# A change to a kernel

A Trainium2 kernel in Tile. Each change is traced through the code before it is run; then its result is given, and at the end why.

## The inputs

From the reference program:

~~~python
D_MODEL = 2048
BATCH = 1
SEQ = 256
DEPTH = 1
N_BRANCH = 4
BRANCH_W = D_MODEL // 4
FOX_HEADS = 8
FOX_HD = BRANCH_W // FOX_HEADS
Q_BLOCK = 128
CONV_W = BRANCH_W
CONV_K = 31
GLA_HEADS = 4
GLA_DK = BRANCH_W // 2
GLA_DV = BRANCH_W
GLA_HK = GLA_DK // GLA_HEADS
GLA_HV = GLA_DV // GLA_HEADS
GLA_RANK = 16
GLA_TEMP = 16.0
GLA_CHUNK = 16
POOL_GROUPS = 4
POOL_GW = BRANCH_W // POOL_GROUPS
POOL_WINDOWS = (2, 4, 8, 16)
D_FF = 5632
FFN_K = 3
EPS = 1e-6
IN_SIZES = (BRANCH_W, BRANCH_W, BRANCH_W, FOX_HEADS,
            2 * CONV_W,
            GLA_DK, GLA_DK, GLA_DV, GLA_RANK, GLA_DV,
            BRANCH_W,
            N_BRANCH * D_MODEL)
D_IN = sum(IN_SIZES)
kernel_name = "hybrid_fox_conformer_gla_pool_block"
_first_inputs = setup_inputs
_narrow_inputs = setup_inputs
~~~

The reference program's inputs, by name, type and shape:

~~~text
x: float32 [1, 256, 2048]
norm1_g: float32 [1, 2048]
w_in: float32 [1, 2048, 12824]
fox_fb: float32 [1, 8]
fox_qg: float32 [1, 64]
fox_kg: float32 [1, 64]
conv_dw: float32 [1, 31, 512]
conv_db: float32 [1, 512]
conv_ln_g: float32 [1, 512]
conv_ln_b: float32 [1, 512]
gla_wa: float32 [1, 16, 256]
gla_ba: float32 [1, 256]
gla_og: float32 [1, 512]
pool_w: float32 [1, 4, 128, 128]
pool_scale: float32 [1, 512]
gate_b: float32 [1, 8192]
w_branch: float32 [1, 4, 512, 2048]
w_out: float32 [1, 2048, 2048]
norm2_g: float32 [1, 2048]
ffn_up: float32 [1, 2048, 11264]
ffn_dw: float32 [1, 3, 11264]
ffn_db: float32 [1, 11264]
ffn_down: float32 [1, 5632, 2048]
~~~

## The kernel

This version passes the check below.

~~~python
from contextlib import ExitStack
import numpy as np
import concourse.bass as bass
import concourse.tile as tile
from concourse import mybir
from concourse._compat import with_exitstack
F32 = mybir.dt.float32
F32R = mybir.dt.float32r
U8 = mybir.dt.uint8
AF = mybir.ActivationFunctionType
ALU = mybir.AluOpType
AX = mybir.AxisListType
PSUM = bass.MemoryType.PSUM
P = 128
S = 256
NT = 2
D = 2048
KT = D // P
BW = 512
NB = 4
DFF = 5632
NPAIR = DFF // BW
FH, FD = 8, 64
GH = 4
CK = 31
EPS = 1e-6
C_FOX, W_FOX = 0, 1544
C_CZ = 1544
C_GQ, C_GK = 2568, 2824
C_GV, W_GLA = 3080, 1040
C_PZ = 4120
C_GT = 4632
LEVELS = (64, 32, 16, 8, 4, 2, 1)
NEG = -1e30
LOAD = 4 * BW
WR = 3
DOWN = (3, 3, 2, 3)
WINDOWS = (2, 4, 8, 16)
K_ID = 0
K_T = 128
K_TLO = K_T + 7 * 128
K_TUP = K_TLO + 128
K_M = K_TUP + 128
K_CB = K_M + 7 * 128
K_RC = K_CB + 256
K_SEL = K_RC + 64
K_MS = K_SEL + 1024
K_ALL = K_MS + 2
PAD = 32
V_N2 = 0
V_PS = V_N2 + 16
V_OG = V_PS + 4
V_LG = V_OG + 4
V_LB = V_LG + 4
V_CB = V_LB + 4
V_QG = V_CB + 4
V_KG = V_QG + 1
V_CW = V_KG + 1
V_FW = V_CW + 4 * CK
V_FB = V_FW + 3 * 88
V_ALL = V_FB + 88
VEC = dict(n2=V_N2, ps=V_PS, og=V_OG, lg=V_LG, lb=V_LB, cb=V_CB, qg=V_QG, kg=V_KG, cw=V_CW, fw=V_FW, fb=V_FB)
def shape_constants():
    c = np.zeros((P, K_ALL), np.float32)
    u = np.arange(P)[:, None]
    t = np.arange(P)[None, :]
    c[:, K_ID : K_ID + P] = u == t
    for i, h in enumerate(LEVELS):
        same = u // h == t // h
        up = (t // h) % 2 == 1
        c[:, K_T + i * P : K_T + (i + 1) * P] = same & np.where(up, u <= t, u > t)
        c[:, K_M + i * P : K_M + (i + 1) * P] = (u // (2 * h) == t // (2 * h)) & ((u // h) % 2 == 0) & up
    c[:, K_TLO : K_TLO + P] = u > t
    c[:, K_TUP : K_TUP + P] = u <= t
    c[:, K_CB + P : K_CB + 2 * P] = np.where(t <= u, 0.0, NEG)
    for g, w in enumerate(WINDOWS):
        c[:, K_RC + 16 * g : K_RC + 16 * (g + 1)] = 1.0 / np.minimum(np.arange(16) + 1, w)
    for h in range(FH):
        for r in (h, FH + h):
            r += 64 * (h % 2)
            c[r, K_SEL + h * P : K_SEL + (h + 1) * P] = 1.0
    for b in (0, 64):
        c[b : b + 8, K_MS + 1] = 1.0
        c[b + 8 : b + 16, K_MS] = 1.0
        c[b + 8 : b + 16, K_MS + 1] = -1.0
    return c
@with_exitstack
def layer(ctx, tc, a):
    nc = tc.nc
    V, A, T = nc.vector, nc.scalar, nc.tensor
    w_in = a["w_in"][0]
    w_out = a["w_out"][0]
    w_branch = a["w_branch"][0]
    ffn_up = a["ffn_up"][0]
    ffn_down = a["ffn_down"][0]
    cst = ctx.enter_context(tc.tile_pool(name="cst", bufs=1))
    ident = cst.tile([P, P], F32, name="ident")
    ones = cst.tile([P, P], F32, name="ones")
    warm = cst.tile([P, 1], F32, name="warm")
    vecT = cst.tile([P, V_ALL], F32, name="vecT")
    rstd = cst.tile([P, NT], F32, name="rstd")
    tri = cst.tile([P, P], F32, name="tri")
    rc = cst.tile([P, 64], F32, name="rc")
    cst.tile([P, PAD // 4], F32, name="pad")
    wp = ctx.enter_context(tc.tile_pool(name="wp", bufs=3))
    ap_ = ctx.enter_context(tc.tile_pool(name="act", bufs=4))
    accp = ctx.enter_context(tc.tile_pool(name="accp", bufs=4, space=PSUM))
    tpp = ctx.enter_context(tc.tile_pool(name="tpp", bufs=2, space=PSUM))
    mxp = ctx.enter_context(tc.tile_pool(name="mxp", bufs=2, space=PSUM))
    V.memset(ones, 1.0)
    A.activation(warm, ones[:, 0:1], AF.Sqrt)
    pw_ = mxp.tile([P, 512], F32, name="mx")
    for _ in range(12):
        T.matmul(pw_[:, :P], ones, ones, start=True, stop=True)
    bg = []
    credit = [0.0]
    def pump(ns):
        credit[0] += ns
        while bg and credit[0] > 0:
            try:
                credit[0] -= next(bg[0])
            except StopIteration:
                bg.pop(0)
        if not bg:
            credit[0] = 0.0
    later = []
    def step(ns):
        if later:
            f = later.pop(0)
            if f is not None:
                f()
        else:
            pump(ns)
    def flush():
        while later:
            step(0)
    def drain():
        while bg:
            for _ in bg[0]:
                pass
            bg.pop(0)
        credit[0] = 0.0
    def wtile(name, dt, ks, n, size, bufs=None):
        w = wp.tile([P, size], dt, name=name, bufs=bufs)
        return w[:, : ks * BW].rearrange("p (j n) -> p j n", j=ks)[:, :, :n]
    def units(src, c0, n, sizes, loads):
        k0 = have = 0
        loads = list(loads)
        for ks in sizes:
            if k0 == have:
                m = loads.pop(0)
                raw = wtile("wr", F32, m, n, LOAD, WR)
                nc.sync.dma_start(
                    out=raw,
                    in_=src[k0 * P : (k0 + m) * P, c0 : c0 + n].rearrange("(j p) n -> p j n", p=P),
                )
                base, have = k0, k0 + m
            part = raw[:, k0 - base : k0 - base + ks]
            hi = wtile("wh", F32R, ks, n, 2 * BW)
            A.copy(out=hi, in_=part)
            lo = wtile("wl", F32R, ks, n, 2 * BW)
            V.tensor_tensor(out=lo, in0=part, in1=hi.bitcast(F32), op=ALU.subtract)
            yield k0, hi, lo
            k0 += ks
    def product(src, c0, n, stat, sizes=None, loads=None, tail=False):
        nk = len(stat)
        acc = [accp.tile([P, 512], F32, name="acc") for _ in range(NT)]
        for k0, hi, lo in units(src, c0, n, sizes or [2] * (nk // 2), loads or [4] * (nk // 4)):
            ks = hi.shape[1]
            for ts in ((0,), (1,)) if tail and k0 + ks == nk else ((0, 1),):
                for j in range(ks):
                    xh, xl = stat[k0 + j]
                    for t in ts:
                        s = slice(t * P, (t + 1) * P)
                        o = acc[t][:, :n]
                        T.matmul(o, xh[:, s], hi[:, j], start=(k0 + j == 0), stop=False)
                        T.matmul(o, xl[:, s], hi[:, j], start=False, stop=False)
                for j in range(ks):
                    xh, _ = stat[k0 + j]
                    for t in ts:
                        s = slice(t * P, (t + 1) * P)
                        T.matmul(
                            acc[t][:, :n], xh[:, s], lo[:, j], start=False, stop=(k0 + j == nk - 1)
                        )
            step(1200.0)
        return acc
    def rsqrt(pool, ssq, n, scale, tag):
        v = pool.tile([P, n], F32, name=tag + "v", tag=tag + "v")
        V.tensor_scalar(v, ssq, scale, EPS, ALU.mult, ALU.add)
        r = pool.tile([P, n], F32, name=tag + "r", tag=tag + "r")
        A.activation(r, v, AF.Sqrt)
        V.reciprocal(out=r, in_=r)
        e = pool.tile([P, n], F32, name=tag + "e", tag=tag + "e")
        V.tensor_tensor(out=e, in0=v, in1=r, op=ALU.mult)
        V.tensor_tensor(out=e, in0=e, in1=r, op=ALU.mult)
        V.tensor_scalar(e, e, -0.5, 1.5, ALU.mult, ALU.add)
        V.tensor_tensor(out=r, in0=r, in1=e, op=ALU.mult)
        return r
    def split_out(hi, lo, src, scale=None):
        if scale is None:
            A.copy(out=hi, in_=src)
            V.tensor_tensor(out=lo, in0=src, in1=hi.bitcast(F32), op=ALU.subtract)
        else:
            A.activation(hi, src, AF.Identity, scale=scale)
            V.scalar_tensor_tensor(
                out=lo, in0=src, scalar=scale, in1=hi.bitcast(F32), op0=ALU.mult, op1=ALU.subtract
            )
    def act_tiles():
        return (
            ap_.tile([P, 4, S], F32R, name="ah", tag="ah"),
            ap_.tile([P, 4, S], F32R, name="al", tag="al"),
        )
    def transposed(get, scales=None, tiles=None):
        hi, lo = tiles or act_tiles()
        for b in range(2):
            pt = tpp.tile([P, 2, S], F32, name="pt")
            for i in range(2):
                for t in range(NT):
                    T.transpose(pt[:, i, t * P : (t + 1) * P], get(t, 2 * b + i), ident)
            if scales is None:
                split_out(hi[:, 2 * b : 2 * b + 2], lo[:, 2 * b : 2 * b + 2], pt)
            else:
                for i in range(2):
                    split_out(hi[:, 2 * b + i], lo[:, 2 * b + i], pt[:, i], scales[2 * b + i])
        return hi, lo
    def stationary(pairs):
        return [(hi[:, j], lo[:, j]) for hi, lo in pairs for j in range(4)]
    with ExitStack() as ph1:
        op_ = ph1.enter_context(tc.tile_pool(name="op", bufs=2))
        p1 = ph1.enter_context(tc.tile_pool(name="p1", bufs=1))
        gp = ph1.enter_context(tc.tile_pool(name="gp", bufs=5))
        y = p1.tile([P, NT, D], F32, name="y")
        n1g = p1.tile([P, 16], F32, name="n1g")
        A.dma_start(out=n1g, in_=a["n1T"])
        hT = [act_tiles() for _ in range(4)]
        hS = stationary(hT)
        xts = [gp.tile([P, 4, S], F32, name="gt") for _ in range(4)]
        sqs = p1.tile([P, 4, S], F32, name="sqs")
        def load_x(*halves):
            for c in halves:
                nc.sync.dma_start(
                    out=xts[c // 2][:, 2 * (c % 2) : 2 * (c % 2) + 2],
                    in_=a["xT"][:, 2 * c * S : (2 * c + 2) * S].rearrange("p (c t) -> p c t", t=S),
                )
        def make_h(*blocks):
            for c in blocks:
                q, i = c // 4, c % 4
                split_out(hT[q][0][:, i], hT[q][1][:, i], xts[q][:, i], n1g[:, c : c + 1])
        def make_ssq(q):
            if q == 0:
                A.activation(sqs, xts[q], AF.Square)
            else:
                sq = gp.tile([P, 4, S], F32, name="gt")
                A.activation(sq, xts[q], AF.Square)
                V.tensor_tensor(out=sqs, in0=sqs, in1=sq, op=ALU.add)
        def make_rstd():
            sx = p1.tile([P, S], F32, name="sqx")
            V.tensor_reduce(out=sx, in_=sqs.rearrange("p c t -> p t c"), axis=AX.X, op=ALU.add)
            ps = mxp.tile([P, 512], F32, name="mx")
            for t in range(NT):
                T.matmul(ps[:, t : t + 1], sx[:, t * P : (t + 1) * P], ones[:, 0:1], start=True, stop=True)
            V.tensor_copy(out=rstd, in_=rsqrt(p1, ps[:, 0:NT], NT, 1.0 / D, "x"))
        def vec(name, i=0):
            return vecT[:, VEC[name] + i : VEC[name] + i + 1]
        def o_tiles():
            return (
                op_.tile([P, 4, S], F32R, name="oh", tag="oh"),
                op_.tile([P, 4, S], F32R, name="ol", tag="ol"),
            )
        def z_scaled(dst, acc, n=BW):
            for t in range(NT):
                A.activation(dst[:, t], acc[t][:, :n], AF.Identity, scale=rstd[:, t : t + 1])
        def z_tok(dst, c0, w, n):
            for b0 in range(0, w, n):
                m = min(n, w - b0)
                z_scaled(dst[:, :, b0 : b0 + m], product(w_in, c0 + b0, m, hS), m)
        def transposed_to(outs, src):
            def half(b):
                pt = tpp.tile([P, 2, S], F32, name="pt")
                for i in range(2):
                    for t in range(NT):
                        c = 2 * b + i
                        T.transpose(
                            pt[:, i, t * P : (t + 1) * P], src[:, t, c * P : (c + 1) * P], ident
                        )
                outs[b](pt)
            later.extend([None, lambda: half(0), lambda: half(1)])
        def gates(n):
            out = []
            for d in range(4):
                bias = gp.tile([P, BW], F32, name="gb", tag="gb", bufs=3)
                col = n * D + d * BW
                nc.sync.dma_start(
                    out=bias, in_=a["gate_b"][0:1, col : col + BW].partition_broadcast(P)
                )
                acc = product(w_in, C_GT + col, BW, hS)
                g = gp.tile([P, NT, BW], F32, name="gt")
                for t in range(NT):
                    V.scalar_tensor_tensor(
                        out=g[:, t], in0=acc[t], scalar=rstd[:, t : t + 1], in1=bias,
                        op0=ALU.mult, op1=ALU.add,
                    )
                A.activation(g, g, AF.Sigmoid)
                out.append(g)
            return out
        def branch(n, g, oT, first=False, done=None):
            st = stationary([oT])
            for d in range(4):
                acc = product(w_branch[n], d * BW, BW, st)
                for t in range(NT):
                    yd = y[:, t, d * BW : (d + 1) * BW]
                    if first:
                        V.tensor_tensor(out=yd, in0=acc[t], in1=g[d][:, t], op=ALU.mult)
                    else:
                        V.tensor_tensor(out=g[d][:, t], in0=acc[t], in1=g[d][:, t], op=ALU.mult)
                        V.tensor_tensor(out=yd, in0=yd, in1=g[d][:, t], op=ALU.add)
                if done is not None:
                    done(d)
        def bcast(ap, dim, n):
            ap = ap.unsqueeze(dim)
            shape = list(ap.shape)
            shape[dim] = n
            return ap.to_broadcast(shape)
        def pool_branch(pp, pw, sA, oT):
            s0, s1 = sA
            sm = pp.tile([P, 4, S], F32, name="pmix")
            for g in range(4):
                src, dst = (s0, s1)
                for i in range(g + 1):
                    sh = 1 << i
                    V.tensor_tensor(
                        out=dst[:, 16:], in0=src[:, g, 16:] if i == 0 else src[:, 16:],
                        in1=src[:, g, 16 - sh : 16 + S - sh] if i == 0 else src[:, 16 - sh : 16 + S - sh],
                        op=ALU.add,
                    )
                    src, dst = dst, (s1 if dst is not s1 else pool_tmp)
                    yield 340
                V.tensor_tensor(
                    out=sm[:, g, 0:16], in0=src[:, 16:32], in1=rc[:, 16 * g : 16 * g + 16], op=ALU.mult
                )
                V.tensor_tensor(
                    out=sm[:, g, 0:16], in0=sm[:, g, 0:16], in1=s0[:, g, 16:32], op=ALU.subtract
                )
                V.scalar_tensor_tensor(
                    out=sm[:, g, 16:], in0=src[:, 32:], scalar=1.0 / WINDOWS[g], in1=s0[:, g, 32:],
                    op0=ALU.mult, op1=ALU.subtract,
                )
                yield 600
            yield 2600
            for g in range(4):
                pm = mxp.tile([P, 512], F32, name="mx")
                T.matmul(pm[:, :S], pw[:, g], sm[:, g], start=True, stop=True)
                split_out(oT[0][:, g], oT[1][:, g], pm[:, :S], vec("ps", g))
                yield 1300
        def conv_branch(pp, up, oT):
            acc = pp.tile([P, 4, S], F32, name="cacc")
            for j in range(CK):
                for c in range(4):
                    if j == 0:
                        V.tensor_scalar(
                            acc[:, c], up[:, c, 0:S], vec("cw", c), vec("cb", c), ALU.mult, ALU.add
                        )
                    else:
                        V.scalar_tensor_tensor(
                            out=acc[:, c], in0=up[:, c, j : j + S], scalar=vec("cw", 4 * j + c),
                            in1=acc[:, c], op0=ALU.mult, op1=ALU.add,
                        )
                    yield 340
            nrm = pp.tile([P, NT, BW], F32, name="cnrm")
            for t in range(NT):
                pt = mxp.tile([P, 512], F32, name="mx")
                for c in range(4):
                    T.transpose(pt[:, c * P : (c + 1) * P], acc[:, c, t * P : (t + 1) * P], ident)
                st = pp.tile([P, 6], F32, name="cst6", bufs=2)
                V.bn_stats(out=st, in_=pt)
                mv = pp.tile([P, 2], F32, name="cmv", bufs=2)
                V.bn_aggr(out=mv, in_=st)
                r = rsqrt(pp, mv[:, 1:2], 1, 1.0, f"cv{t}")
                V.tensor_scalar(nrm[:, t], pt, mv[:, 0:1], r, ALU.subtract, ALU.mult)
                yield 2000
            for b in range(2):
                pt = mxp.tile([P, 512], F32, name="mx")
                ov = pp.tile([P, 2, S], F32, name="cov", bufs=2)
                for i in range(2):
                    c = 2 * b + i
                    for t in range(NT):
                        T.transpose(
                            pt[:, i * S + t * P : i * S + (t + 1) * P],
                            nrm[:, t, c * P : (c + 1) * P], ident,
                        )
                    A.activation(
                        ov[:, i], pt[:, i * S : (i + 1) * S], AF.Silu, bias=vec("lb", c), scale=vec("lg", c)
                    )
                split_out(oT[0][:, 2 * b : 2 * b + 2], oT[1][:, 2 * b : 2 * b + 2], ov)
                yield 700
        def logsig(pp, src, n, tag):
            e = pp.tile([P, n], F32, name=tag + "e")
            A.activation(e, src, AF.Abs)
            A.activation(e, e, AF.Exp, scale=-1.0)
            A.activation(e, e, AF.Ln, bias=1.0)
            return e
        def gla_branch(pp, zc, gqT, gkT, tms, msk, wab, oT):
            aug = pp.tile([32, S], F32, name="aug")
            V.memset(aug, 1.0)
            pa = mxp.tile([P, 512], F32, name="mx")
            for t in range(NT):
                T.transpose(pa[:16, t * P : (t + 1) * P], zc[:, t, 512:528], ident)
            V.tensor_copy(out=aug[0:16], in_=pa[:16, :S])
            lh = pp.tile([P, NT, 256], F32R, name="lh")
            ll = pp.tile([P, NT, 256], F32R, name="ll")
            pl = mxp.tile([P, 512], F32, name="mx")
            for t in range(NT):
                T.matmul(
                    pl[:, t * 256 : (t + 1) * 256], aug[0:17, t * P : (t + 1) * P], wab[0:17],
                    start=True, stop=True,
                )
            e = logsig(pp, pl, 512, "gl")
            la = pp.tile([P, 512], F32, name="la")
            V.tensor_scalar(la, pl, 0.0, 1.0 / 16.0, ALU.min, ALU.mult)
            V.scalar_tensor_tensor(
                out=la, in0=e, scalar=-1.0 / 16.0, in1=la, op0=ALU.mult, op1=ALU.add
            )
            split_out(lh.rearrange("p t d -> p (t d)"), ll.rearrange("p t d -> p (t d)"), la)
            yield 5200
            sr = pp.tile([P, NT, BW], F32, name="sr")
            A.activation(sr, zc[:, :, 528:1040], AF.Sigmoid)
            V.tensor_tensor(out=sr, in0=sr, in1=zc[:, :, 528:1040], op=ALU.mult)
            yield 1100
            go = pp.tile([P, NT, BW], F32, name="go")
            gss = pp.tile([P, NT * GH], F32, name="gss")
            X = pp.tile([P, 2, NT, 8, P], F32, name="gx")
            for dt in range(2):
                ds = slice(dt * P, (dt + 1) * P)
                for t in range(NT):
                    for b in range(2):
                        px = mxp.tile([P, 512], F32, name="mx")
                        if b == 0:
                            parts = ((px, tms[:, 0:512]),)
                        else:
                            parts = (
                                (px[:, 0:384], tms[:, 512:896]),
                                (px[:, 384:512], tms[:, 896 + t * P : 896 + (t + 1) * P]),
                            )
                        for o, m in parts:
                            T.matmul(o, lh[:, t, ds], m, start=True, stop=False)
                            T.matmul(o, ll[:, t, ds], m, start=False, stop=True)
                        A.activation(
                            X[:, dt, t, 4 * b : 4 * b + 4].rearrange("p l s -> p (l s)"), px, AF.Exp
                        )
                        yield 700
            for li, h in enumerate(LEVELS):
                xv = X[:, :, :, li].rearrange("p d t (b u h) -> p (d t) b u h", u=2, h=h)
                for u_, src in ((1, gqT), (0, gkT)):
                    sv = src.rearrange("p d (t b u h) -> p (d t) b u h", t=NT, u=2, h=h)
                    V.tensor_tensor(
                        out=xv[:, :, :, u_], in0=xv[:, :, :, u_], in1=sv[:, :, :, u_], op=ALU.mult
                    )
                yield 700
            for t, src in ((0, gkT), (1, gqT)):
                V.tensor_tensor(
                    out=X[:, :, t, 7], in0=X[:, :, t, 7], in1=src[:, :, t * P : (t + 1) * P], op=ALU.mult
                )
            yield 700
            at = pp.tile([P, 2, 4, P], F32, name="at")
            ao = pp.tile([P, 2, 2, P], F32, name="ao")
            for li in (7, 0, 1, 2, 3, 4, 5, 6):
                pss = [mxp.tile([P, 512], F32, name="mx") for _ in range(2)]
                for dt in range(2):
                    for t in range(NT):
                        for h in range(2):
                            hs = slice(h * 64, (h + 1) * 64)
                            q = 2 * dt + t
                            if li == 7:
                                l_, r_ = (x[hs, dt, t * P : (t + 1) * P] for x in (gkT, gqT))
                            else:
                                l_ = r_ = X[hs, dt, t, li]
                            T.matmul(pss[h][:, q * P : (q + 1) * P], l_, r_, start=True, stop=True)
                for h in range(2):
                    pv_ = pss[h].rearrange("p (q s) -> p q s", q=4)
                    if li == 7:
                        V.tensor_tensor(out=at[:, h], in0=pv_, in1=bcast(ident, 1, 4), op=ALU.mult)
                    else:
                        V.copy_predicated(at[:, h], bcast(msk[:, li * P : (li + 1) * P], 1, 4), pv_)
                yield 1300
            for h in range(2):
                hs = slice(h * 64, (h + 1) * 64)
                ps = mxp.tile([P, 512], F32, name="mx")
                for dt in range(2):
                    T.matmul(
                        ps[:, dt * P : (dt + 1) * P], X[hs, dt, 0, 7], X[hs, dt, 1, 7], start=True, stop=True
                    )
                A.copy(out=ao[:, h], in_=ps[:, :256].rearrange("p (d s) -> p d s", d=2))
            for dt in range(2):
                po = mxp.tile([P, 512], F32, name="mx")
                for t in range(NT):
                    for h in range(2):
                        c = (2 * dt + h) * P
                        o = po[:, (2 * t + h) * P : (2 * t + h + 1) * P]
                        if t == 1:
                            T.matmul(o, ao[:, h, dt], zc[:, 0, c : c + P], start=True, stop=False)
                        T.matmul(o, at[:, h, 2 * dt + t], zc[:, t, c : c + P], start=(t == 0), stop=True)
                for t in range(NT):
                    for h in range(2):
                        q = GH * t + 2 * dt + h
                        A.activation(
                            go[:, t, (2 * dt + h) * P : (2 * dt + h + 1) * P],
                            po[:, (2 * t + h) * P : (2 * t + h + 1) * P],
                            AF.Square, accum_out=gss[:, q : q + 1],
                        )
                A.copy(
                    out=go[:, :, dt * 256 : (dt + 1) * 256], in_=po.rearrange("p (t c) -> p t c", t=NT)
                )
                yield 100
            r = rsqrt(pp, gss, NT * GH, 1.0 / P, "gr")
            for t in range(NT):
                gv = go[:, t].rearrange("p (h d) -> p h d", h=GH)
                V.tensor_tensor(
                    out=gv, in0=gv, in1=bcast(r[:, t * GH : (t + 1) * GH], 2, P), op=ALU.mult
                )
            V.tensor_tensor(out=go, in0=go, in1=sr, op=ALU.mult)
            yield 3000
            yield from o_transposed(go, oT, [vec("og", c) for c in range(4)])
        def o_transposed(src, oT, scales=None):
            for b in range(2):
                pt = mxp.tile([P, 512], F32, name="mx")
                for i in range(2):
                    for t in range(NT):
                        c = 2 * b + i
                        T.transpose(
                            pt[:, i * S + t * P : i * S + (t + 1) * P],
                            src[:, t, c * P : (c + 1) * P], ident,
                        )
                if scales is None:
                    split_out(
                        oT[0][:, 2 * b : 2 * b + 2], oT[1][:, 2 * b : 2 * b + 2],
                        pt.rearrange("p (i s) -> p i s", i=2),
                    )
                else:
                    for i in range(2):
                        c = 2 * b + i
                        split_out(oT[0][:, c], oT[1][:, c], pt[:, i * S : (i + 1) * S], scales[c])
                yield 700
        def fox_branch(pp, za, fb, sel, cb, msel, oT):
            rq = pp.tile([P, NT * 16], F32, name="fss")
            for t in range(NT):
                sq = pp.tile([P, 1024], F32, name="fsq")
                A.activation(sq, za[:, t, 0:1024], AF.Square)
                V.tensor_reduce(
                    out=rq[:, t * 16 : (t + 1) * 16], in_=sq.rearrange("p (h d) -> p h d", d=FD),
                    axis=AX.X, op=ALU.add,
                )
                yield 1200
            r = rsqrt(pp, rq, NT * 16, 1.0 / FD, "fr")
            for t in range(NT):
                zv = za[:, t, 0:1024].rearrange("p (h d) -> p h d", d=FD)
                V.tensor_tensor(
                    out=zv, in0=zv, in1=bcast(r[:, t * 16 : (t + 1) * 16], 2, FD), op=ALU.mult
                )
                yield 1200
            qs = pp.tile([P, 1], F32, name="fqs")
            V.tensor_scalar(qs, vec("qg"), vec("kg"), FD**-0.5, ALU.mult, ALU.mult)
            qkT = pp.tile([P, 4, 2, S], F32, name="fqk")
            for pr in range(4):
                pt = mxp.tile([P, 512], F32, name="mx")
                for i in range(2):
                    for t in range(NT):
                        T.transpose(
                            pt[:, i * S + t * P : i * S + (t + 1) * P],
                            za[:, t, i * 512 + pr * P : i * 512 + (pr + 1) * P], ident,
                        )
                A.activation(qkT[:, pr, 0], pt[:, 0:S], AF.Identity, scale=qs)
                V.tensor_copy(out=qkT[:, pr, 1], in_=pt[:, S : 2 * S])
                yield 340
            lf = pp.tile([P, NT, 8], F32, name="flf")
            for t in range(NT):
                V.tensor_tensor(out=lf[:, t], in0=za[:, t, 1536:1544], in1=fb, op=ALU.add)
            lff = lf.rearrange("p t h -> p (t h)")
            e = logsig(pp, lff, 16, "fl")
            V.tensor_scalar(lff, lff, 0.0, None, ALU.min)
            V.tensor_tensor(out=lff, in0=lff, in1=e, op=ALU.subtract)
            nlf = pp.tile([P, NT, P], F32, name="fnl")
            V.memset(nlf, 0.0)
            for i in (0, 8, 64, 72):
                V.tensor_scalar(nlf[:, :, i : i + 8], lf, -1.0, None, ALU.mult)
            yield 900
            pc = mxp.tile([P, 512], F32, name="mx")
            for t in range(NT):
                o = pc[:, 8 * t : 8 * t + 8]
                if t:
                    T.matmul(o, ones, lf[:, 0], start=True, stop=False)
                T.matmul(o, tri, lf[:, t], start=(t == 0), stop=True)
            ct = pp.tile([P, NT * 8], F32, name="fct")
            V.tensor_copy(out=ct, in_=pc[:, 0:16])
            pn = mxp.tile([P, 512], F32, name="mx")
            for t in range(NT):
                o = pn[:, t * P : (t + 1) * P]
                if t:
                    T.matmul(o, nlf[:, 0], ones, start=True, stop=False)
                T.matmul(o, nlf[:, t], tri, start=(t == 0), stop=True)
            ch = pp.tile([P, S], F32R, name="fch")
            V.tensor_copy(out=ch, in_=pn[:, :S])
            cm = pp.tile([P, S], F32, name="fcm")
            V.tensor_scalar(cm, ch.bitcast(F32), msel[:, 1:2], None, ALU.mult)
            cr = pp.tile([P, S], F32R, name="fcr")
            V.scalar_tensor_tensor(
                out=cr, in0=pn[:, :S], scalar=msel[:, 0:1], in1=cm, op0=ALU.mult, op1=ALU.add
            )
            yield 1200
            fo = pp.tile([P, NT, BW], F32, name="fo")
            for t in range(NT):
                w = P * (t + 1)
                nh = 4 // (t + 1)
                scs = [pp.tile([P, 4, S], F32, name="fsc", bufs=2) for _ in range(2)]
                for h2 in range(t + 1):
                    pss = [mxp.tile([P, 512], F32, name="mx") for _ in range(2)]
                    for i in range(nh):
                        hl = h2 * nh + i
                        for step_ in range(2):
                            for hf in range(2):
                                h = 2 * hl + hf
                                hs = slice(hf * 64, hf * 64 + 64)
                                o = pss[hf][:, i * w : (i + 1) * w]
                                if step_ == 0:
                                    T.matmul(
                                        o, qkT[hs, hl, 0, t * P : (t + 1) * P], qkT[hs, hl, 1, 0:w],
                                        start=True, stop=False,
                                    )
                                else:
                                    T.matmul(o, sel[hs, h], cr[hs, 0:w], start=False, stop=True)
                    for hf in range(2):
                        for i in range(nh):
                            hl = h2 * nh + i
                            h = 2 * hl + hf
                            V.scalar_tensor_tensor(
                                out=scs[hf][:, hl, :w], in0=pss[hf][:, i * w : (i + 1) * w],
                                scalar=ct[:, 8 * t + h : 8 * t + h + 1],
                                in1=cb[:, S - w :], op0=ALU.add, op1=ALU.add,
                            )
                    yield 1700
                for hf in range(2):
                    sc = scs[hf]
                    mx = pp.tile([P, 4], F32, name="fmx", bufs=2)
                    V.tensor_reduce(out=mx, in_=sc[:, :, :w], axis=AX.X, op=ALU.max)
                    V.tensor_scalar(mx, mx, -1.0, None, ALU.mult)
                    sm = pp.tile([P, 4], F32, name="fsm", bufs=2)
                    for hl in range(4):
                        A.activation(
                            sc[:, hl, :w], sc[:, hl, :w], AF.Exp, bias=mx[:, hl : hl + 1],
                            accum_out=sm[:, hl : hl + 1],
                        )
                    V.reciprocal(out=sm, in_=sm)
                    yield 700 * (t + 1)
                    pT = pp.tile([P, NT, 4, P], F32, name="fpT", bufs=2)
                    for s_ in range(t + 1):
                        pt = mxp.tile([P, 512], F32, name="mx")
                        for hl in range(4):
                            T.transpose(
                                pt[:, hl * P : (hl + 1) * P], sc[:, hl, s_ * P : (s_ + 1) * P], ident
                            )
                        A.copy(out=pT[:, s_].rearrange("p h t -> p (h t)"), in_=pt)
                    po = mxp.tile([P, 512], F32, name="mx")
                    for hl in range(4):
                        h = 2 * hl + hf
                        for s_ in range(t + 1):
                            T.matmul(
                                po[:, hl * FD : (hl + 1) * FD], pT[:, s_, hl],
                                za[:, s_, 1024 + h * FD : 1024 + (h + 1) * FD],
                                start=(s_ == 0), stop=(s_ == t),
                            )
                    V.tensor_tensor(
                        out=fo[:, t].rearrange("p (h u d) -> p h u d", u=2, d=FD)[:, :, hf],
                        in0=po[:, 0:256].rearrange("p (h d) -> p h d", d=FD),
                        in1=bcast(sm, 2, FD), op=ALU.mult,
                    )
                    yield 400
            yield from o_transposed(fo, oT)
        with tc.tile_pool(name="pDB", bufs=1) as pp:
            up = pp.tile([P, 4, CK - 1 + S], F32, name="up")
            V.memset(up[:, :, 0 : CK - 1], 0.0)
            load_x(0)
            make_h(0, 1)
            later += [
                lambda: (load_x(1), make_h(2, 3)),
                lambda: load_x(2, 3),
                lambda: (make_h(4, 5, 6, 7), load_x(4, 5)),
                None,
                lambda: (make_h(8, 9, 10, 11), load_x(6, 7)),
                None,
                lambda: make_h(12, 13, 14, 15),
            ]
            acc = product(w_in, C_CZ + BW, BW, hS, sizes=(1, 1) + (2,) * 7, loads=(1, 1, 2, 4, 4, 4))
            flush()
            A.dma_start(out=ident, in_=a["consts"][:, K_ID : K_ID + P])
            A.dma_start(out=vecT, in_=a["vecs"])
            A.dma_start(out=tri, in_=a["consts"][:, K_TUP : K_TUP + P])
            A.dma_start(out=rc, in_=a["consts"][:, K_RC : K_RC + 64])
            sg = gp.tile([P, NT, BW], F32, name="gt")
            def gate_evac():
                for t in range(NT):
                    A.activation(sg[:, t], acc[t], AF.Sigmoid, scale=rstd[:, t : t + 1])
            later += [lambda q=q: make_ssq(q) for q in range(4)] + [make_rstd, gate_evac]
            acca = product(w_in, C_CZ, BW, hS)
            for t in range(NT):
                V.scalar_tensor_tensor(
                    out=sg[:, t], in0=acca[t], scalar=rstd[:, t : t + 1], in1=sg[:, t],
                    op0=ALU.mult, op1=ALU.mult,
                )
            transposed_to(
                [lambda pt, b=b: A.copy(out=up[:, 2 * b : 2 * b + 2, CK - 1 :], in_=pt) for b in range(2)], sg
            )
            oB = o_tiles()
            later.append(lambda: bg.append(conv_branch(pp, up, oB)))
            pw = pp.tile([P, 4, P], F32, name="pw")
            A.dma_start(out=pw, in_=a["pool_w"][0].rearrange("g c d -> c g d"))
            s0 = pp.tile([P, 4, 16 + S], F32, name="s0")
            V.memset(s0[:, :, 0:16], 0.0)
            s1 = pp.tile([P, 16 + S], F32, name="s1")
            V.memset(s1[:, 0:16], 0.0)
            pool_tmp = pp.tile([P, 16 + S], F32, name="s2")
            V.memset(pool_tmp[:, 0:16], 0.0)
            zd = gp.tile([P, NT, BW], F32, name="gt")
            z_tok(zd, C_PZ, BW, BW)
            transposed_to(
                [lambda pt, b=b: A.copy(out=s0[:, 2 * b : 2 * b + 2, 16:], in_=pt) for b in range(2)], zd
            )
            oD = o_tiles()
            later.append(lambda: bg.insert(0, pool_branch(pp, pw, (s0, s1), oD)))
            g = gates(3)
            branch(3, g, oD, first=True)
            drain()
        with tc.tile_pool(name="pC", bufs=1) as pp:
            stg = pp.tile([P, 2, NT, 8, P], F32, name="gx").rearrange("p d t l s -> p (d t l s)")[:, : 16 * P]
            A.dma_start(out=stg, in_=a["consts"][:, K_T : K_T + 16 * P])
            tms = pp.tile([P, 9 * P], F32R, name="tms")
            A.copy(out=tms, in_=stg[:, : 9 * P])
            msk = pp.tile([P, 7 * P], U8, name="msk")
            A.copy(out=msk, in_=stg[:, 9 * P :])
            wab = pp.tile([32, 256], F32, name="wab")
            A.dma_start(out=wab[0:16], in_=a["gla_wa"][0])
            A.dma_start(out=wab[16:17], in_=a["gla_ba"])
            gqT = pp.tile([P, 2, S], F32, name="gqT")
            gkT = pp.tile([P, 2, S], F32, name="gkT")
            zc = pp.tile([P, NT, W_GLA], F32, name="zc")
            zq = gp.tile([P, NT, BW], F32, name="gt")
            z_tok(zq, C_GQ, BW, BW)
            transposed_to(
                [
                    lambda pt: A.activation(gqT, pt, AF.Copy, scale=64**-0.5),
                    lambda pt: A.copy(out=gkT, in_=pt),
                ],
                zq,
            )
            z_tok(zc, C_GV, W_GLA, 348)
            oC = o_tiles()
            bg.append(gla_branch(pp, zc, gqT, gkT, tms, msk, wab, oC))
            g = gates(1)
            branch(1, g, oB)
            drain()
        with tc.tile_pool(name="pA", bufs=1) as pp:
            za = pp.tile([P, NT, W_FOX], F32, name="za")
            fb = pp.tile([P, 8], F32, name="fb")
            A.dma_start(out=fb, in_=a["fox_fb"].partition_broadcast(P))
            cb = pp.tile([P, S], F32, name="cb")
            A.dma_start(out=cb, in_=a["consts"][:, K_CB : K_CB + S])
            sst = pp.tile([P, 1024], F32, name="sst")
            A.dma_start(out=sst, in_=a["consts"][:, K_SEL : K_SEL + 1024])
            sel = pp.tile([P, 8, P], F32R, name="sel")
            A.copy(out=sel.rearrange("p h t -> p (h t)"), in_=sst)
            msel = pp.tile([P, 2], F32, name="msel")
            A.dma_start(out=msel, in_=a["consts"][:, K_MS : K_MS + 2])
            z_tok(za, C_FOX, W_FOX, 386)
            oA = o_tiles()
            bg.append(fox_branch(pp, za, fb, sel, cb, msel, oA))
            g = gates(2)
            branch(2, g, oC)
            g = gates(0)
            drain()
            yT = []
            branch(
                0, g, oA,
                done=lambda d: yT.append(
                    transposed(lambda t, i: y[:, t, (4 * d + i) * P : (4 * d + i + 1) * P])
                ),
            )
    hp = ctx.enter_context(tc.tile_pool(name="hp", bufs=4))
    p2 = ctx.enter_context(tc.tile_pool(name="p2", bufs=1))
    x2 = p2.tile([P, NT, D], F32, name="x2")
    nc.sync.dma_start(out=x2, in_=a["x"][0].rearrange("(t p) d -> p t d", p=P))
    yS = stationary(yT)
    h2S = []
    ss2 = p2.tile([P, NT, 4], F32, name="ss2")
    for d in range(4):
        acc = product(w_out, d * BW, BW, yS)
        for t in range(NT):
            xd = x2[:, t, d * BW : (d + 1) * BW]
            V.tensor_tensor(out=xd, in0=acc[t], in1=xd, op=ALU.add)
        hi = hp.tile([P, 4, S], F32R, name="h2h", tag="h2h")
        lo = hp.tile([P, 4, S], F32R, name="h2l", tag="h2l")
        for b in range(2):
            pt = tpp.tile([P, 2, S], F32, name="pt")
            for i in range(2):
                c = 4 * d + 2 * b + i
                for t in range(NT):
                    T.transpose(pt[:, i, t * P : (t + 1) * P], x2[:, t, c * P : (c + 1) * P], ident)
            for i in range(2):
                c = 4 * d + 2 * b + i
                split_out(hi[:, 2 * b + i], lo[:, 2 * b + i], pt[:, i], vec("n2", c))
        h2S += stationary([(hi, lo)])
        for t in range(NT):
            sq = p2.tile([P, BW], F32, name="sq2", bufs=2)
            A.activation(
                sq, x2[:, t, d * BW : (d + 1) * BW], AF.Square, accum_out=ss2[:, t, d : d + 1]
            )
    s2 = p2.tile([P, NT], F32, name="s2s")
    V.tensor_reduce(out=s2, in_=ss2, axis=AX.X, op=ALU.add)
    rstd2 = rsqrt(p2, s2, NT, 1.0 / D, "x2")
    up_ = ctx.enter_context(tc.tile_pool(name="fu", bufs=2))
    def half(pair, is_v, u):
        acc = product(ffn_up, (NPAIR if is_v else 0) * BW + pair * BW, BW, h2S)
        pu = up_.tile([P, NT, BW], F32, name="pu")
        for t in range(NT):
            A.activation(pu[:, t], acc[t], AF.Identity, scale=rstd2[:, t : t + 1])
        def conv(b):
            pt = tpp.tile([P, 2, S], F32, name="pt")
            for i in range(2):
                c = 2 * b + i
                for t in range(NT):
                    T.transpose(pt[:, i, t * P : (t + 1) * P], pu[:, t, c * P : (c + 1) * P], ident)
            for i in range(2):
                c = 2 * b + i
                ch = (NPAIR if is_v else 0) * 4 + pair * 4 + c
                A.activation(
                    u[:, c], pt[:, i], AF.Identity, bias=vec("fb", ch), scale=vec("fw", 2 * 88 + ch)
                )
                for sh, tap in ((1, 1), (2, 0)):
                    V.scalar_tensor_tensor(
                        out=u[:, c, sh:], in0=pt[:, i, : S - sh], scalar=vec("fw", tap * 88 + ch),
                        in1=u[:, c, sh:], op0=ALU.mult, op1=ALU.add,
                    )
                if not is_v:
                    A.activation(u[:, c], u[:, c], AF.Silu)
        later.extend([lambda: conv(0), lambda: conv(1)])
    def pair_up(pair):
        ua = up_.tile([P, 4, S], F32, name="ua")
        uv = up_.tile([P, 4, S], F32, name="uv")
        hi, lo = act_tiles()
        half(pair, False, ua)
        half(pair, True, uv)
        def glu():
            V.tensor_tensor(out=uv, in0=ua, in1=uv, op=ALU.mult)
            split_out(hi, lo, uv)
        later.append(glu)
        return hi, lo
    out = a["out"][0].rearrange("(t p) d -> p t d", p=P)
    def down(pairs, tiles, last):
        st = stationary(tiles)
        w = ffn_down[pairs[0] * BW : (pairs[-1] + 1) * BW]
        for d in range(4):
            ds = slice(d * BW, (d + 1) * BW)
            acc = product(w, d * BW, BW, st, tail=last and d == 3)
            for t in range(NT):
                V.tensor_tensor(out=x2[:, t, ds], in0=acc[t], in1=x2[:, t, ds], op=ALU.add)
                if last:
                    nc.sync.dma_start(out=out[:, t, ds], in_=x2[:, t, ds])
    pending = None
    p0 = 0
    for size in DOWN:
        pairs = list(range(p0, p0 + size))
        p0 += size
        tiles = []
        for i, pr in enumerate(pairs):
            tiles.append(pair_up(pr))
            if i == 0 and pending is not None:
                down(*pending, False)
        pending = (pairs, tiles)
    down(*pending, True)
def feature_columns(inputs):
    cols = [inputs[n][0].reshape(-1, P) for n in ("norm2_g", "pool_scale", "gla_og", "conv_ln_g", "conv_ln_b", "conv_db")]
    cols += [np.tile(inputs[n][0], 2)[None] for n in ("fox_qg", "fox_kg")]
    cols += [inputs[n][0].reshape(-1, P) for n in ("conv_dw", "ffn_dw", "ffn_db")]
    return np.ascontiguousarray(np.concatenate(cols, axis=0).T)
_INS = [
    "x", "norm1_g", "w_in", "fox_fb", "fox_qg", "fox_kg", "conv_dw", "conv_db", "conv_ln_g", "conv_ln_b",
    "gla_wa", "gla_ba", "gla_og", "pool_w", "pool_scale", "gate_b", "w_branch", "w_out", "norm2_g",
    "ffn_up", "ffn_dw", "ffn_db", "ffn_down",
]
def kernel(**inputs):
    import concourse.bacc as bacc
    from concourse.bass_utils import run_bass_kernel_spmd
    nc = bacc.Bacc("TRN2", target_bir_lowering=False, num_devices=1)
    given = {n: np.ascontiguousarray(inputs[n]) for n in _INS}
    given["consts"] = shape_constants()
    given["xT"] = np.ascontiguousarray(inputs["x"][0].T.reshape(KT, P, S).transpose(1, 0, 2).reshape(P, KT * S))
    given["n1T"] = np.ascontiguousarray(inputs["norm1_g"][0].reshape(KT, P).T)
    given["vecs"] = feature_columns(inputs)
    arrays, args = {}, {}
    for n, v in given.items():
        arrays[f"in_{n}"] = v
        args[n] = nc.dram_tensor(f"in_{n}", v.shape, mybir.dt.from_np(v.dtype), kind="ExternalInput").ap()
    args["out"] = nc.dram_tensor("out", (1, S, D), F32, kind="ExternalOutput").ap()
    with tile.TileContext(nc) as tc:
        layer(tc, args)
    r = run_bass_kernel_spmd(nc, [arrays], core_ids=[0])
    return r.results[0]["out"]
~~~

## The check

Each version is built for the chip and then run in the instruction-level simulator with its race detector on. The run must end, and the outputs must be finite and agree with the reference within bounds. A version can fail by a data race, a semaphore race, a deadlock, NaN or inf, wrong values, a read of memory that it has not written, or a refusal by the build. The simulator fills memory that was never written with NaN and refuses most reads of bytes that still belong to an earlier tile. Tile gives a tile its slot at its first write; tiles of one tag take their slots in the order in which the code first writes them, while other ready work may be reordered; a deadlock over slots is found when the kernel is built.

## Change 1, to the kernel above

~~~diff
--- before.py
+++ after.py
@@ -34,7 +34,7 @@
 NEG = -1e30
 LOAD = 4 * BW
 WR = 3
-DOWN = (3, 3, 2, 3)
+DOWN = (3, 3, 2, 2, 1)
 WINDOWS = (2, 4, 8, 16)
 K_ID = 0
 K_T = 128
@@ -46,7 +46,7 @@
 K_SEL = K_RC + 64
 K_MS = K_SEL + 1024
 K_ALL = K_MS + 2
-PAD = 32
+PAD = 1440
 V_N2 = 0
 V_PS = V_N2 + 16
 V_OG = V_PS + 4
@@ -56,10 +56,8 @@
 V_QG = V_CB + 4
 V_KG = V_QG + 1
 V_CW = V_KG + 1
-V_FW = V_CW + 4 * CK
-V_FB = V_FW + 3 * 88
-V_ALL = V_FB + 88
-VEC = dict(n2=V_N2, ps=V_PS, og=V_OG, lg=V_LG, lb=V_LB, cb=V_CB, qg=V_QG, kg=V_KG, cw=V_CW, fw=V_FW, fb=V_FB)
+V_ALL = V_CW + 4 * CK
+VEC = dict(n2=V_N2, ps=V_PS, og=V_OG, lg=V_LG, lb=V_LB, cb=V_CB, qg=V_QG, kg=V_KG, cw=V_CW)
 def shape_constants():
     c = np.zeros((P, K_ALL), np.float32)
     u = np.arange(P)[:, None]
@@ -815,42 +813,52 @@
     V.tensor_reduce(out=s2, in_=ss2, axis=AX.X, op=ALU.add)
     rstd2 = rsqrt(p2, s2, NT, 1.0 / D, "x2")
     up_ = ctx.enter_context(tc.tile_pool(name="fu", bufs=2))
+    shifted = []
+    for i in range(2):
+        zs = []
+        for sh in (1, 2):
+            zt = p2.tile([P, NT, BW], F32, name=f"z{sh}{i}")
+            V.memset(zt[0:sh, 0, :], 0.0)
+            zs.append(zt)
+        shifted.append(zs)
     def half(pair, is_v, u):
-        acc = product(ffn_up, (NPAIR if is_v else 0) * BW + pair * BW, BW, h2S)
+        n = (NPAIR if is_v else 0) + pair
+        acc = product(ffn_up, n * BW, BW, h2S)
+        taps = up_.tile([P, 4, BW], F32, name="taps")
+        nc.sync.dma_start(
+            out=taps.rearrange("p k c -> p (k c)"), in_=a["taps"][n : n + 1, :].partition_broadcast(P)
+        )
         pu = up_.tile([P, NT, BW], F32, name="pu")
         for t in range(NT):
             A.activation(pu[:, t], acc[t], AF.Identity, scale=rstd2[:, t : t + 1])
-        def conv(b):
-            pt = tpp.tile([P, 2, S], F32, name="pt")
-            for i in range(2):
-                c = 2 * b + i
-                for t in range(NT):
-                    T.transpose(pt[:, i, t * P : (t + 1) * P], pu[:, t, c * P : (c + 1) * P], ident)
-            for i in range(2):
-                c = 2 * b + i
-                ch = (NPAIR if is_v else 0) * 4 + pair * 4 + c
-                A.activation(
-                    u[:, c], pt[:, i], AF.Identity, bias=vec("fb", ch), scale=vec("fw", 2 * 88 + ch)
-                )
-                for sh, tap in ((1, 1), (2, 0)):
-                    V.scalar_tensor_tensor(
-                        out=u[:, c, sh:], in0=pt[:, i, : S - sh], scalar=vec("fw", tap * 88 + ch),
-                        in1=u[:, c, sh:], op0=ALU.mult, op1=ALU.add,
-                    )
-                if not is_v:
-                    A.activation(u[:, c], u[:, c], AF.Silu)
-        later.extend([lambda: conv(0), lambda: conv(1)])
+        zs = shifted[is_v]
+        for sh, zt in zip((1, 2), zs):
+            nc.gpsimd.dma_start(
+                out=zt[sh:P].rearrange("p t c -> p (t c)"), in_=pu[0 : P - sh].rearrange("p t c -> p (t c)")
+            )
+            nc.gpsimd.dma_start(out=zt[0:sh, 1, :], in_=pu[P - sh : P, 0, :])
+        def tap(k):
+            return taps[:, k].unsqueeze(1).to_broadcast([P, NT, BW])
+        def conv(k):
+            if k == 2:
+                V.tensor_tensor(out=u, in0=pu, in1=tap(2), op=ALU.mult)
+                V.tensor_tensor(out=u, in0=u, in1=tap(3), op=ALU.add)
+            else:
+                zt = zs[1 - k]
+                V.tensor_tensor(out=zt, in0=zt, in1=tap(k), op=ALU.mult)
+                V.tensor_tensor(out=u, in0=u, in1=zt, op=ALU.add)
+                if k == 0 and not is_v:
+                    A.activation(u, u, AF.Silu)
+        later.extend([None, lambda: conv(2), lambda: conv(1), lambda: conv(0)])
     def pair_up(pair):
-        ua = up_.tile([P, 4, S], F32, name="ua")
-        uv = up_.tile([P, 4, S], F32, name="uv")
-        hi, lo = act_tiles()
+        ua = up_.tile([P, NT, BW], F32, name="ua")
+        uv = up_.tile([P, NT, BW], F32, name="uv")
+        tiles = act_tiles()
         half(pair, False, ua)
         half(pair, True, uv)
-        def glu():
-            V.tensor_tensor(out=uv, in0=ua, in1=uv, op=ALU.mult)
-            split_out(hi, lo, uv)
-        later.append(glu)
-        return hi, lo
+        later.append(lambda: V.tensor_tensor(out=uv, in0=ua, in1=uv, op=ALU.mult))
+        later.append(lambda: transposed(lambda t, i: uv[:, t, i * P : (i + 1) * P], tiles=tiles))
+        return tiles
     out = a["out"][0].rearrange("(t p) d -> p t d", p=P)
     def down(pairs, tiles, last):
         st = stationary(tiles)
@@ -877,7 +885,7 @@
 def feature_columns(inputs):
     cols = [inputs[n][0].reshape(-1, P) for n in ("norm2_g", "pool_scale", "gla_og", "conv_ln_g", "conv_ln_b", "conv_db")]
     cols += [np.tile(inputs[n][0], 2)[None] for n in ("fox_qg", "fox_kg")]
-    cols += [inputs[n][0].reshape(-1, P) for n in ("conv_dw", "ffn_dw", "ffn_db")]
+    cols += [inputs[n][0].reshape(-1, P) for n in ("conv_dw",)]
     return np.ascontiguousarray(np.concatenate(cols, axis=0).T)
 _INS = [
     "x", "norm1_g", "w_in", "fox_fb", "fox_qg", "fox_kg", "conv_dw", "conv_db", "conv_ln_g", "conv_ln_b",
@@ -893,6 +901,10 @@
     given["xT"] = np.ascontiguousarray(inputs["x"][0].T.reshape(KT, P, S).transpose(1, 0, 2).reshape(P, KT * S))
     given["n1T"] = np.ascontiguousarray(inputs["norm1_g"][0].reshape(KT, P).T)
     given["vecs"] = feature_columns(inputs)
+    given["taps"] = np.ascontiguousarray(
+        np.concatenate([inputs["ffn_dw"][0], inputs["ffn_db"]], axis=0)
+        .reshape(4, 2 * NPAIR, BW).transpose(1, 0, 2).reshape(2 * NPAIR, 4 * BW)
+    )
     arrays, args = {}, {}
     for n, v in given.items():
         arrays[f"in_{n}"] = v
~~~

### Trace

1. Hunks in order.
   - `DOWN` goes from (3, 3, 2, 3) to (3, 3, 2, 2, 1).
   - `PAD` goes from 32 to 1440.
   - `V_FW`, `V_FB` and their `VEC` keys go, so `vecT` shrinks.
   - Four persistent tiles `z10`, `z20`, `z11`, `z21` are added in `p2`, with memset heads.
   - `half` gains `taps` (pool `fu`), four `nc.gpsimd` DMAs from `pu`, and a token-major `conv(k)`.
   - `pair_up` now transposes after the product.
   - `feature_columns` loses two inputs, and `given["taps"]` is new.

2. `DOWN`: 3+3+2+2+1 = 11 = `NPAIR`. The groups are 0-2, 3-5, 6-7, 8-9 and 10. For size 1, `nk` is 4, so sizes are [2, 2] and loads are [4]: one `wr` load serves two units. With `tail`, `k0 + ks == nk` holds at k0 = 2, and start and stop still fall at k = 0 and k = 3. The shape works.

3. `PAD` and `vecT`: `V_CW` = 38 and `V_ALL` = 38 + 124 = 162, against 514 before. That frees 352 × 4 = 1408 bytes, and 32 + 1408 = 1440, so `cst` keeps its size and phase 1 does not grow. `feature_columns` yields 16+4+4+4+4+4+1+1+124 = 162 columns, matching. The remaining `vec(...)` calls use n2, ps, og, lg, lb, cb, qg, kg and cw. The `fb` in `fox_branch` is a tile argument, not a `vec` key.

4. Phase-2 space per partition.
   - `cst`: about 3968 bytes.
   - `wp`: 24576 + 12288 + 12288 = 49152.
   - `act`: 32768. `hp`: 32768.
   - `p2`: 16384 + 4096 + 16384 for the z tiles + about 160 = 37024.
   - `fu`: 2 × (8192 + 3 × 4096) = 40960.

   The total is about 196640 bytes, against the roughly 208 KiB (212992) that the Trainium skill's SBUF page gives as usable. It fits by about 16 KiB.

5. Could the four z tiles share one slot, being assigned to one variable `zt` in a bufs=1 pool? They carry distinct names. That the tag follows the name shows in `mxp`: `pm`, `ps`, `pt`, `pc` and others all use name="mx", and only a shared tag lets accp 4 + tpp 2 + mxp 2 equal eight banks. The four z tiles are therefore four tags with one slot each.

6. Are all bytes of a z tile written before `V.tensor_tensor(out=zt, in0=zt, ...)`? Take sh = 2. The memset covers rows 0-1 at t=0. `zt[sh:P]` covers rows 2-127 for both t. `zt[0:sh, 1, :]` covers rows 0-1 at t=1. The union is the tile. Row p, t=1, p<2 receives `pu[126+p, 0]`, which is token 128+p-2, as required; rows above receive `pu[p-2, t]`.

   The multiply is in place, and the memset is not repeated. The head is 0 × tap, which remains zero on each of the eleven trips, and the DMAs refill everything else. The head therefore survives.

7. Convolution order: the old code gave weight 2 to the current token, weight 1 to shift 1, weight 0 to shift 2, plus bias. The new `conv(2)` forms `pu*tap(2) + tap(3)`; `conv(1)` uses `zs[0]` (shift 1); `conv(0)` uses `zs[1]` (shift 2), followed by Silu for the a side. These agree.

   In the host array, `ffn_dw[0]` is tap-major with 88 × 128 = 11264 channels per tap, as the old index `tap * 88 + ch` shows. Concatenating the bias gives (4, 11264) → (4, 22, 512) → (22, 4, 512) → (22, 2048). Row n holds channels 512n onward, the columns of `ffn_up` read by `n * BW`. The tile view `[P, 4, BW]` then has tap k at `taps[:, k]`. The loop over `given` creates `a["taps"]`.

8. Closures and trace order. `taps`, `pu`, `zs` and `u` belong to one call of `half`. An ffn_up product has 16/2 = 8 steps. After the a half, `later` holds 4 entries, all consumed in the v product. After the v half it holds 4 + 2 = 6.
   - Pair 0: the six run in pair 1's a product.
   - Pair 3: they run in `down` of 0-2, whose first product has exactly 6 steps.
   - Pair 8: `down` of 6-7 has 4 steps per product, so the last two run in its second product.
   - Pair 10: likewise in `down` of 8-9. The final `down` on pair 10 is traced after its tiles are written.

   Does any `down` read unfinished tiles? The last tile of 6-7 is pair 7, finished in pair 8's a product before `down(6,7)`. The same goes for pair 9 with pair 10. No reader precedes its writer.

9. Slots. `act` has 4 per tag. Pair 3's tile is written while 0, 1 and 2 are live: four in use. Pair 4's is written in pair 5's a product, after all of `down(0-2)` is traced. For pairs 8, 9 and 10 at most three are live.

   `pu` and `taps` have two slots. The third `pu` is first written after pair 1's a product, when pair 0's a-side `conv(0)` is already traced in the v product. `ua` of pair 2 is first written long after the multiply that ends pair 0's. A possible cycle is `taps` on the sync queue holding back weight loads; its wait is for a `conv(0)` two halves earlier, whose predecessors need only weights issued before that `taps`. The cycle does not form.

10. Ordering of the SBUF-to-SBUF copies. GpSimd-issued DMAs finish in any order, as the skill's DMA page says. The two writes to one z tile are disjoint, and neither reads the other. Their source `pu` is written by ScalarE, their readers are on VectorE, and the next refill overwrites bytes that VectorE read. All are tile accesses, so Tile's tracked RAW and WAR dependencies supply the semaphores. No cast is involved: F32 to F32. Pieces at partitions 1, 2, 126 and 127 are touched only by DMA; VectorE operands start at partition 0, including the memset.

11. `transposed(..., tiles=tiles)` is the existing path: `get(t, 2b+i)` slices `uv[:, t, i*P:(i+1)*P]`, with four transposes into one `pt` bank of 2 KiB. The groups open in `accp` lie in other banks, so their written-bits are untouched. `u` and `tap(k)` are both [P, 2, 512], and the broadcast with step 0 is only an input.

12. Weighing: no fault was found. The riskiest access is the in-place z tile refilled by GpSimd DMAs while its zero head is written only once. It is closed by `V.memset(zt[0:sh, 0, :], 0.0)` with the two disjoint DMA targets and Tile's tracking. The forecast is that the version passes, with residual doubt over first use of the GpSimd DMA path.

Verdict before the run: it passes the check (chance of passing: 87 in 100).

### Result

The version passed the check. It also gave the right result on a Trainium2 chip.

## Why change 1 passed

A near version read memory that it had not written, or went out of bounds:

~~~text
RuntimeError: Attempt to read data for sbuf tensor ah_10629 (id: 1537) accessed memory that's potentially conflicting with
  - ah_8613 (line 208, id: 1245)
~~~

From that version to this one:

~~~diff
--- before.py
+++ after.py
@@ -35,5 +35,5 @@
 LOAD = 4 * BW
 WR = 3
-DOWN = (3, 3, 2, 3)
+DOWN = (3, 3, 2, 2, 1)
 WINDOWS = (2, 4, 8, 16)
 K_ID = 0
~~~

The easiest place to break is the last group. `later` holds six entries after each v half: `None`, three `conv`, the multiply and the `transposed` that first writes the pair's `ah`/`al`. Each entry runs only in `step`, after a unit's matmuls are traced.

With `DOWN = (3, 3, 2, 2, 1)`, `down` of pairs 8 and 9 stands between `pair_up(10)` and the final `down`. Its products have four steps each, so the sixth entry runs in the second product, before pair 10 is read.

With `(3, 3, 2, 3)`, the only line that differs, `down(*pending, True)` follows `pair_up(10)` directly. Its first product has six units. Units five and six (k0 = 8 and 10) read pair 10's tiles after only four and five entries have run, while `transposed` comes after unit six. That fits the message: a read of `ah_10629` whose bytes conflict with `ah_8613`. Likely these are pair 10's tile and an earlier pair's.

The original kernel had the same `DOWN`, but queued only three entries (two `conv`, `glu`), done by unit three. The rule comes from the code's trace order and the message: the writer must be traced before its reader.

The trace in hindsight. The forecast was right. Step 8 decided it: it counts six entries and places pair 10's "likewise in `down` of 8-9", so that "The final `down` on pair 10 is traced after its tiles are written". Recounted, four steps in the first product and two in the second agree.

Step 12 misranks: "The riskiest access is the in-place z tile". The near version, with the same z code, fails at an `ah` read; the access that most needed closing is pair 10's tile in the final `down`, which step 8 had closed. Steps 3, 4 and 9 recount correctly: 352 × 4 = 1408, 196640 bytes, at most four `act` tiles live. The run and chip result settle the doubt over GpSimd DMAs.

To carry over. When a change lengthens a deferred-work queue drained one entry per product unit, count the steps between the last enqueue and the first unit that reads its result, above all for the final group, where no other product may intervene.
